# Interleaved column order for the layer-0 gate projection, the last `dn0b` quad sent through DRAM, and a split first load of x with a rearranged prologue on the tensor engine

A Trainium2 kernel in raw Bass, reviewed for correctness before it was run.

## The reference

~~~python
import math
import jax, jax.numpy as jnp
from jax import lax
import numpy as np
D_MODEL = 2048
BATCH = 1
SEQ = 256
DEPTH = 2
N_MIXERS = 2
PLE_DIM = 256
D_FF = ((8 * D_MODEL // 3 + 255) // 256) * 256
EPS = 1e-6
GM_WIDTH = D_MODEL
GM_CHUNK = 128
GM_HEAD_DIM = 128
GM_HEADS = GM_WIDTH // GM_HEAD_DIM
S5_WIDTH = D_MODEL
S5_GROUP = 16
S5_GROUPS = S5_WIDTH // S5_GROUP
S5_STATE = 64
DT_MIN = 1e-3
DT_MAX = 1e-1
N_A = (DEPTH + 1) // 2
N_B = DEPTH // 2
kernel_name = "hybrid_gmlp_s5_interleaved_trunk"
def _rms_norm(x, g):
    xf = x.astype(jnp.float32)
    y = xf * lax.rsqrt(jnp.mean(xf * xf, axis=-1, keepdims=True) + EPS)
    return (y * g.astype(jnp.float32)).astype(x.dtype)
def _layer_norm(x, g, b):
    xf = x.astype(jnp.float32)
    mu = jnp.mean(xf, axis=-1, keepdims=True)
    xc = xf - mu
    y = xc * lax.rsqrt(jnp.mean(xc * xc, axis=-1, keepdims=True) + EPS)
    return (y * g.astype(jnp.float32) + b.astype(jnp.float32)).astype(x.dtype)
def _gmlp_mixer(h, w_in, ln_g, ln_b, w_s, b_s, w_out):
    bsz, seq, _ = h.shape
    z = jax.nn.gelu(h @ w_in)
    u, v = jnp.split(z, 2, axis=-1)
    v = _layer_norm(v, ln_g, ln_b)
    vc = v.reshape(bsz, seq // GM_CHUNK, GM_CHUNK, GM_HEADS, GM_HEAD_DIM)
    causal = jnp.tril(jnp.ones((GM_CHUNK, GM_CHUNK), dtype=bool))
    w_causal = jnp.where(causal, w_s, jnp.zeros_like(w_s)).astype(v.dtype)
    sv = jnp.einsum('hts,bnshd->bnthd', w_causal, vc) + b_s.T[:, :, None].astype(v.dtype)
    return (u * sv.reshape(bsz, seq, GM_WIDTH)) @ w_out
def _lin_combine(left, right):
    a_l, b_l = left
    a_r, b_r = right
    return a_r * a_l, a_r * b_l + b_r
def _s5_mixer(h, w_in, a_re, a_im, log_dt, b_re, b_im, c_re, c_im, d, w_out):
    f32 = jnp.float32
    bsz, seq, _ = h.shape
    u = (h @ w_in).astype(f32)
    lam = lax.complex(a_re.astype(f32), a_im.astype(f32))
    dt = jnp.exp(log_dt.astype(f32))[:, None]
    lam_bar = jnp.exp(lam * dt)
    b_bar = ((lam_bar - 1.0) / lam)[..., None] * lax.complex(b_re.astype(f32), b_im.astype(f32))
    ug = u.reshape(bsz, seq, S5_GROUPS, S5_GROUP)
    bu = lax.complex(jnp.einsum('blgc,gpc->blgp', ug, jnp.real(b_bar)),
                     jnp.einsum('blgc,gpc->blgp', ug, jnp.imag(b_bar)))
    a = jnp.broadcast_to(lam_bar, (1, seq) + lam_bar.shape)
    _, s = lax.associative_scan(_lin_combine, (a, bu), axis=1)
    y = (jnp.einsum('blgp,gcp->blgc', jnp.real(s), c_re.astype(f32))
         - jnp.einsum('blgp,gcp->blgc', jnp.imag(s), c_im.astype(f32)))
    y = y.reshape(bsz, seq, S5_WIDTH) + d.astype(f32) * u
    g = jax.nn.gelu(y).astype(h.dtype)
    val, gate = jnp.split(g @ w_out, 2, axis=-1)
    return val * jax.nn.sigmoid(gate)
def _swiglu(h, w1, w3, w2):
    return (jax.nn.silu(h @ w1) * (h @ w3)) @ w2
def _normal(k, shape, scale):
    return jax.random.normal(k, shape, jnp.float32) * scale
def setup_inputs(seed: int = 0) -> dict:
    key = jax.random.key(seed)
    ks = jax.random.split(key, 32)
    D = D_MODEL
    x = _normal(ks[0], (BATCH, SEQ, D), 1.0)
    p = _normal(ks[1], (DEPTH, BATCH, SEQ, PLE_DIM), 1.0)
    norm_mix = 1.0 + _normal(ks[2], (DEPTH, D), 0.02)
    norm_ffn = 1.0 + _normal(ks[3], (DEPTH, D), 0.02)
    norm_ple = 1.0 + _normal(ks[4], (DEPTH, D), 0.02)
    norm_final = 1.0 + _normal(ks[5], (D,), 0.02)
    gm_w_in = _normal(ks[6], (N_A, D, 2 * GM_WIDTH), D ** -0.5)
    gm_ln_g = 1.0 + _normal(ks[7], (N_A, GM_WIDTH), 0.02)
    gm_ln_b = _normal(ks[8], (N_A, GM_WIDTH), 0.02)
    gm_w_s = _normal(ks[9], (N_A, GM_HEADS, GM_CHUNK, GM_CHUNK), GM_CHUNK ** -0.5)
    gm_b_s = 1.0 + _normal(ks[10], (N_A, GM_HEADS, GM_CHUNK), 0.02)
    gm_w_out = _normal(ks[11], (N_A, GM_WIDTH, D), GM_WIDTH ** -0.5)
    s5_w_in = _normal(ks[12], (N_B, D, S5_WIDTH), D ** -0.5)
    s5_a_re = -0.5 + _normal(ks[13], (N_B, S5_GROUPS, S5_STATE), 0.01)
    n_idx = jnp.arange(S5_STATE, dtype=jnp.float32)
    s5_a_im = math.pi * n_idx + _normal(ks[14], (N_B, S5_GROUPS, S5_STATE), 0.01)
    s5_log_dt = jax.random.uniform(ks[15], (N_B, S5_GROUPS), jnp.float32,
                                   math.log(DT_MIN), math.log(DT_MAX))
    b_scale = (S5_GROUP ** -0.5) / math.sqrt(2.0)
    s5_b_re = _normal(ks[16], (N_B, S5_GROUPS, S5_STATE, S5_GROUP), b_scale)
    s5_b_im = _normal(ks[17], (N_B, S5_GROUPS, S5_STATE, S5_GROUP), b_scale)
    c_scale = (S5_STATE ** -0.5) / math.sqrt(2.0)
    s5_c_re = _normal(ks[18], (N_B, S5_GROUPS, S5_GROUP, S5_STATE), c_scale)
    s5_c_im = _normal(ks[19], (N_B, S5_GROUPS, S5_GROUP, S5_STATE), c_scale)
    s5_d = _normal(ks[20], (N_B, S5_WIDTH), 1.0)
    s5_w_out = _normal(ks[21], (N_B, S5_WIDTH, 2 * D), S5_WIDTH ** -0.5)
    ffn_w1 = _normal(ks[22], (DEPTH, D, D_FF), D ** -0.5)
    ffn_w3 = _normal(ks[23], (DEPTH, D, D_FF), D ** -0.5)
    ffn_w2 = _normal(ks[24], (DEPTH, D_FF, D), D_FF ** -0.5)
    ple_w_gate = _normal(ks[25], (DEPTH, D, D), D ** -0.5)
    ple_w_proj = _normal(ks[26], (DEPTH, PLE_DIM, D), PLE_DIM ** -0.5)
    return {
        "x": x, "p": p,
        "norm_mix": norm_mix, "norm_ffn": norm_ffn, "norm_ple": norm_ple, "norm_final": norm_final,
        "gm_w_in": gm_w_in, "gm_ln_g": gm_ln_g, "gm_ln_b": gm_ln_b,
        "gm_w_s": gm_w_s, "gm_b_s": gm_b_s, "gm_w_out": gm_w_out,
        "s5_w_in": s5_w_in, "s5_a_re": s5_a_re, "s5_a_im": s5_a_im, "s5_log_dt": s5_log_dt,
        "s5_b_re": s5_b_re, "s5_b_im": s5_b_im, "s5_c_re": s5_c_re, "s5_c_im": s5_c_im,
        "s5_d": s5_d, "s5_w_out": s5_w_out,
        "ffn_w1": ffn_w1, "ffn_w3": ffn_w3, "ffn_w2": ffn_w2,
        "ple_w_gate": ple_w_gate, "ple_w_proj": ple_w_proj,
    }
def reference(x, p, norm_mix, norm_ffn, norm_ple, norm_final,
              gm_w_in, gm_ln_g, gm_ln_b, gm_w_s, gm_b_s, gm_w_out,
              s5_w_in, s5_a_re, s5_a_im, s5_log_dt, s5_b_re, s5_b_im, s5_c_re, s5_c_im,
              s5_d, s5_w_out,
              ffn_w1, ffn_w3, ffn_w2, ple_w_gate, ple_w_proj):
    for i in range(DEPTH):
        j = i // N_MIXERS
        h = _rms_norm(x, norm_mix[i])
        if i % N_MIXERS == 0:
            x = x + _gmlp_mixer(h, gm_w_in[j], gm_ln_g[j], gm_ln_b[j], gm_w_s[j], gm_b_s[j], gm_w_out[j])
        else:
            x = x + _s5_mixer(h, s5_w_in[j], s5_a_re[j], s5_a_im[j], s5_log_dt[j],
                              s5_b_re[j], s5_b_im[j], s5_c_re[j], s5_c_im[j], s5_d[j], s5_w_out[j])
        x = x + _swiglu(_rms_norm(x, norm_ffn[i]), ffn_w1[i], ffn_w3[i], ffn_w2[i])
        gate = jax.nn.sigmoid(_rms_norm(x, norm_ple[i]) @ ple_w_gate[i])
        x = x + gate * (p[i] @ ple_w_proj[i])
    return _rms_norm(x, norm_final)
_drawn_inputs = setup_inputs
def setup_inputs(seed=0):
    import zlib
    import numpy as np
    out = dict(_drawn_inputs(seed))
    spreads = {}
    factors = {'norm_mix': 3.339,
     'norm_ffn': 10.795,
     'norm_ple': 200.0,
     'norm_final': 20.744,
     'gm_ln_g': 26.571,
     'gm_ln_b': 26.836,
     'gm_b_s': 16.971,
     's5_a_re': 64.0,
     's5_a_im': 33.944,
     's5_log_dt': 36.312,
     's5_b_re': 47.936,
     's5_b_im': 47.072,
     's5_c_re': 47.592,
     's5_c_im': 47.248,
     'p': 5.743,
     's5_w_in': 3.991,
     's5_d': 3.992,
     's5_w_out': 3.512,
     'ple_w_gate': 8.0,
     'ple_w_proj': 5.743}
    for name, (base, spread) in spreads.items():
        noise = np.random.default_rng([zlib.crc32(name.encode()), seed]).standard_normal(out[name].shape)
        drawn = base * np.exp(spread * noise) if base else spread * noise
        out[name] = __import__('jax').numpy.asarray(drawn.astype(out[name].dtype))
    for name, factor in factors.items():
        out[name] = (out[name] * factor).astype(out[name].dtype)
    return out
~~~

## The kernel before

This version passed the check below.

Parts that the change does not touch are left out, as marked.

~~~python
import math
from contextlib import ExitStack
import concourse.bass as bass
from concourse import mybir
F32 = mybir.dt.float32
F32R = mybir.dt.float32r
I32 = mybir.dt.int32
ACT = mybir.ActivationFunctionType
ALU = mybir.AluOpType
AX = mybir.AxisListType
P = 128
TOK = 256
D = 2048
KB = D // P
DFF = 5632
NW = 512
QB = NW // P
NT = D // NW
TK = 2
RAWS = 7
HIS = 5
PLE = 256
EPS = 1e-6
HEADS = 16
FA, FB = 6, 5
GROUPS = 128
CH = 16
ST = 64
T = 8
NC = TOK // T
PAIRS = GROUPS // 2
QP = 4
GB = 8
DUOS = KB // 2
DP = 2 * QP
STAGES = [("v", NT, 8), ("us", NT, 8), ("out0", NT, 8),
          ("up0a", 2 * FA, 8), ("dn0a", NT, 2 * FA), ("up0b", 2 * FB, 8), ("dn0b", NT, 2 * FB), ("gate0", NT, 9),
          ("win", NT, 8), ("out1", 2 * NT, 8),
          ("up1a", 2 * FA, 8), ("dn1a", NT, 2 * FA), ("up1b", 2 * FB, 8), ("dn1b", NT, 2 * FB), ("gate1", NT, 9)]
PROJ_AT = 4
EARLY = [(n, j) for j in range(4) for n in (0, 1)] + [(2, j) for j in range(4)]
EARLY += [(n, j) for j in range(4, 8) for n in (0, 1, 2)]
PAIRED = ("up0a", "up1a", "gate1")
def paired(name, depth):
    late = [j for j in range(depth) if j >= depth - 2]
    if name == "gate1":
        early = [j for j in range(depth) if j < depth - 2]
        return [(0, j) for j in early] + [(1, j) for j in early if j != PROJ_AT] + [(n, j) for n in (0, 1) for j in late] + [(1, PROJ_AT)]
    return [(n, j) for n in (0, 1) for j in range(depth - 2)] + [(n, j) for n in (0, 1) for j in late]
def plan():
    order = []
    for name, cols, depth in STAGES:
        if name in PAIRED:
            order += [(name, n, j) for n, j in paired(name, depth)]
            order += [(name, n, j) for n in range(2, cols) for j in range(depth)]
        elif name == "out1":
            order += [(name, n, j) for n, j in EARLY]
            order += [(name, n, j) for n in range(3, cols) for j in range(depth)]
        else:
            order += [(name, n, j) for n in range(cols) for j in range(depth)]
    return order
ORDER = plan()
TILES = len(ORDER)
INDEX = {key: t for t, key in enumerate(ORDER)}
DEPTH_OF = {name: depth for name, _, depth in STAGES}
# ... lines 66 to 69 left out
def odd_up(stage, n):
    return stage[:2] == "up" and n % 2 == 1
def taken_by_dve(stage, n):
    return stage[:2] in ("dn",) or stage == "out0" or odd_up(stage, n)
COLUMNS = sorted(((end(s, n), s, n) for s, cols, _ in STAGES for n in range(cols)))
ACT_COUNT, Z_COUNT, X_COUNT = {}, {}, {}
for _, s_, n_ in COLUMNS:
    if not taken_by_dve(s_, n_):
        ACT_COUNT[s_, n_] = len(ACT_COUNT) + 1
    if s_ in ("us", "gate0", "gate1") or odd_up(s_, n_) or (s_ == "out1" and n_ % 2):
        Z_COUNT[s_, n_] = len(Z_COUNT) + 1
    if s_ in ("out0", "gate0", "gate1") or s_[:2] == "dn" or (s_ == "out1" and n_ % 2):
        X_COUNT[s_, n_] = len(X_COUNT) + 1
BANKS, OWNER = {}, {}
for s_, n_, j_ in ORDER:
    if j_ == 0:
        if (s_, n_) == ("out1", 2):
            BANKS[s_, n_] = 6
        else:
            c_ = len(OWNER)
            BANKS[s_, n_] = 2 * (c_ % 2)
            OWNER[c_] = (s_, n_)
TURN_OF = {key: c for c, key in OWNER.items()}
QUADS = [("x", n, n, 4 * n, 0, None, 4 + 2 * (n % 2)) for n in range(NT)]
def quads(stage, cols, block, row, after):
    for i, n in enumerate(cols):
        last = i == len(cols) - 1 and stage in ("us", "dn0b") or stage == "gate0"
        at = end(stage, n) + (after if last else 6 if row is None else 7)
        QUADS.append((stage, n, i, block + 4 * i, row, at, 4 if last else None))
quads("us", range(NT), 16, None, 2)
quads("out0", range(NT), 0, 2, 2)
quads("up0a", range(1, 2 * FA, 2), 16, None, 1)
quads("up0b", range(1, 2 * FB, 2), 16, None, 1)
quads("dn0b", range(NT), 0, 4, 1)
quads("gate0", range(NT), 24, 1, 2)
quads("out1", range(1, 2 * NT, 2), 24, 3, 2)
quads("up1a", range(1, 2 * FA, 2), 0, None, 1)
quads("up1b", range(1, 2 * FB, 2), 0, None, 1)
quads("dn1b", range(NT), 24, 5, 1)
FIRST_Q = {}
for i_, q_ in enumerate(QUADS):
    FIRST_Q.setdefault(q_[0], i_)
AFTER = {q_[5]: i_ for i_, q_ in enumerate(QUADS) if q_[5] is not None and q_[6] is not None}
BY_PE = [q for q in range(len(QUADS)) if QUADS[q][6] is not None]
MOVED = [q for q in range(len(QUADS)) if QUADS[q][6] is None]
MOVED_OF = {QUADS[q][0:2]: k for k, q in enumerate(MOVED)}
OUT_GOES = [QUADS[q][5] for q in MOVED]
COMES_IN = [QUADS[q][5] + 3 for q in MOVED]
def moved_before(stage, n):
    return sum(end(*QUADS[q][0:2]) < end(stage, n) for q in MOVED)
OPERAND = {"v": (0, "x"), "us": (0, "x"), "out0": (16, "us"), "up0a": (0, "out0"), "dn0a": (16, "up0a"),
           "up0b": (0, "out0"), "dn0b": (16, "up0b"), "gate0": (0, "dn0b"), "win": (24, "gate0"), "out1": (0, None),
           "up1a": (24, "out1"), "dn1a": (0, "up1a"), "up1b": (24, "out1"), "dn1b": (0, "up1b"), "gate1": (24, "dn1b")}
RMS = {"v": 0, "us": 0, "up0a": 1, "up0b": 1, "gate0": 2, "win": 3, "up1a": 4, "up1b": 4, "gate1": 5}
BUILD_A = [start("up0a", 2 * b) + 9 for b in range(FA)] + [start("dn0a", n) + 5 for n in range(NT)]
BUILD_A += [start("up0b", 2 * b) + 9 for b in range(FB)] + [start("dn0b") + 5]
BUILD_B = [t + 3 for t in BUILD_A]
CT_AT = start("out0") + 11
MIX_AT = [start("us", n - n % 2) + 6 for n in range(NT)]
MIX_BANK = [6, 4, 6, 4]
NORM_AT = [start("us", 0) + 1, start("us", 0) + 4, start("us", 1), start("us", 1) + 4]
SET_AT = start("v", 1) + 2
WT_AT = start("v", 2) + 2
PT1_AT = start("up1a") + 5
LAST = start("gate1", NT - 1)
DEEP = DEPTH_OF["gate1"]
PARTS = [(0, 0, NW), (1, 0, NW // 2), (1, NW // 2, NW)]
W0 = start("win")
U_AT = [W0 + 8 * n + 9 for n in range(NT)]
INTO_AT = [W0 + g for g in (16, 19, 24, 27, 32, 34, 40, 42)]
OUT_AT = [W0 + g for g in (20, 23, 28, 31, 36, 38, 44, 46)]
TAKEN_AT = [t + 1 for t in INTO_AT[:DUOS - 1]] + [INTO_AT[DUOS - 1] - 1]
LOW_AT = [t + 3 + (d == DUOS - 3) for d, t in enumerate(OUT_AT)]
OUT_BANK = [6] * (DUOS - 2) + [4, 4]
Y_AT = [t + 2 for t in OUT_AT]
DSET = [0, 1, 2, 0, 1, 0, 1, 0]
Y_HOME = [0, 0, 0, 0, 0, 1, 0, 1]
HIGH_AT = [t + (d == DUOS - 4) for d, t in enumerate(Y_AT)]
G0 = start("gate0")
TQ_AT = [(G0 + 1, G0 + 3), (G0 + 13, G0 + 15)]
TD_AT = [(G0 + 5, G0 + 7), (G0 + 18, G0 + 20), (W0, W0 + 2)]
TK_AT = [(G0 + 9, G0 + 11), (G0 + 22, G0 + 24), (W0 + 4, W0 + 6)]
TE_AT = [G0 + 12, G0 + 26]
# ... lines 153 to 165 left out
def trunk(nc, x, p, norm_mix, norm_ffn, norm_ple, norm_final, gm_w_in, gm_ln_g, gm_ln_b, gm_w_s, gm_b_s,
# ... lines 167 to 169 left out
    with ctx:
        def sem(name):
            return ctx.enter_context(nc.semaphore(name))
        KBYTE = 1024
        ARENA = 207 * KBYTE
        base = (nc.sbuf_base + 63) // 64 * 64
        arena = ctx.enter_context(nc.sbuf_tensor("arena", [P, ARENA // 4], F32))
# ... lines 177 to 186 left out
        X = place("X", [P, 2, D])
        op_at = top[0]
        OP = place("OP", [P, 40, 2 * TOK], F32R)
        raw_at = top[0]
        RAW = place("RAW", [P, RAWS, TK * NW])
        WLO = place("WLO", [P, RAWS, TK * NW], F32R, at=raw_at)
        WHI = place("WHI", [P, HIS, TK * NW], F32R)
        s_at = top[0]
        S = place("S", [P, 2, NW])
        z_at = top[0]
        Z = place("Z", [P, 2, NW])
        ZT = place("ZT", [P, 4, QB, 2, 32], at=s_at)
        HT = place("HT", [P, 4, QB, 2, 32], at=z_at)
        pt_at = top[0]
        PT = place("PT", [P, 2, 2 * TOK], F32R)
        IDENT = place("IDENT", [P, P])
        VEC = place("VEC", [P, 8, KB])
        RC = place("RC", [P, 7, 2])
        ROOT = place("ROOT", [P, 2])
        ROOTU = place("ROOTU", [P, 2])
        MS = place("MS", [P, 2])
        MSQ = place("MSQ", [P, 2])
        RHO = place("RHO", [P, PAIRS])
        STAT = place("STAT", [P, 2, 5 * 6])
        MV = place("MV", [P, 2, 2])
        LNR = place("LNR", [P, 2, 1])
        EPSB = place("EPSB", [P, 1])
        BSC = place("BSC", [P, HEADS])
        MASKC = place("MASKC", [P, CH])
        HALF = place("HALF", [P, 2])
# ... lines 217 to 227 left out
        WN = op_view("WN", [P, HEADS, P], 32)
        NAT = op_view("NAT", [P, P], 40)
        AN = op_view("AN", [PAIRS, 3, P], 41)
        LDN = op_view("LDN", [PAIRS, 2], 43)
        BS = op_view("BS", [HEADS, P], 43.5)
        PN = op_view("PN", [P, 2, PLE], 44)
        IOTA = op_view("IOTA", [P, 3, 32], 46)
        LG = op_view("LG", [P, 2, D], 64)
        V = f_view("V", [P, 2, D], 0)
        WT = f_view("WT", [P, HEADS, P], 16)
        LAMA = f_view("LAMA", [P, 2, PAIRS, T], 24)
        LAMD = f_view("LAMD", [P, 2, PAIRS, T], 28)
        PW = f_view("PW", [P, 18, PAIRS], 32)
        LP = f_view("LP", [P, 2, T + 1, PAIRS], 36.5)
        SCR = f_view("SCR", [P, 4, 4, PAIRS], 41.25)
        FAC = f_view("FAC", [P, 2, PAIRS], 46.5)
        TURN = f_view("TURN", [P, 2, PAIRS], 47)
        SA = f_view("SA", [P, 3, PAIRS], 47.5)
        PI = f_view("PI", [P, PAIRS], 48.25, I32)
        ROT = op_view("ROT", [P, 2, PAIRS, NC], 64)
        CN = f_view("CN", [P, 2, KB, ST], 0)
        CX = f_view("CX", [P, 2, 2, 2, KB, CH], 8)
        CT = f_view("CT", [P, QP, 2, KB, CH], 0)
        RA = f_view("RA", [P, 2, PAIRS // 2, NC // 2], 32)
        RB = f_view("RB", [P, 2, PAIRS // 2, NC // 2], 36)
        ROTP = f_view("ROTP", [P, 5, 2, PAIRS], 42)
        QT = f_view("QT", [P, QP, 2, CH, T], 16)
        DT = [f_view(f"DT{i}", [P, QP, 2, CH, T], (20, 8)[i]) for i in range(2)]
        QS = f_view("QS", [P, QP * 2, 4, 32], 32)
        TA = f_view("TA", [P, QP, CH, T], 36)
        TB = f_view("TB", [P, QP, CH, T], 38)
        EXPF = [f_view(f"EXPF{i}", [P, T * (CH * T + 1)], (40, 12)[i]) for i in range(2)]
        EXP = [x_[:, 0:T * CH * T].rearrange("p (j c i) -> p j c i", c=CH, i=T) for x_ in EXPF]
        EXPD = [x_[:, :].rearrange("p (j x) -> p j x", x=CH * T + 1) for x_ in EXPF]
        BBAR = f_view("BBAR", [P, 2, QP, CH], 44.125)
        BB = [f_view(f"BB{i}", [P, 2, QP, 2 * CH], (44.625, 47)[i]) for i in range(2)]
        DG = f_view("DG", [P, CH], 45.625)
        BRAW = f_view("BRAW", [P, 2, QP, CH], 46)
        TQ = [f_view(f"TQ{i}", [P, 2, QP, 2, P], 8 * i) for i in range(2)]
        TD = [f_view(f"TD{i}", [P, 2, QP, 2, P], 16 + 8 * i) for i in range(2)] + [op_view("TD2", [P, 2, QP, 2, P], 8)]
        TKK = [f_view(f"TK{i}", [P, 2, GB, P], 32 + 8 * i) for i in range(2)] + [op_view("TK2", [P, 2, GB, P], 16)]
        TE = [op_view(f"TE{i}", [P, 2, DP, NC], 32 + 2 * i) for i in range(2)]
        CA = op_view("CA", [P, 2, DP * NC], 36)
        CB = op_view("CB", [P, 2, DP * NC], 38)
        CV = op_view("CV", [P, 2, DP * NC], 40)
        SD = [op_view(f"SD{i}", [P, 2, DP, NC], 42 + 2 * i) for i in range(2)]
        RT = [op_view(f"RT{i}", [P, DP, NC], 46 + i) for i in range(2)]
        UT = place("UT", [P, 2, NW // 32, NC], at=pt_at)
        UP = [op_view(f"UP{i}", [P, 2, QB, QP, NC], 24 + 4 * i) for i in range(2)]
        YP = [place(f"YP{i}", [P, 2, T, 2, CH], at=(s_at, z_at)[i]) for i in range(2)]
        YG = place("YG", [P, 2, T, NC], at=s_at + 2 * KBYTE)
        VAL = f_view("VAL", [P, 2, NW], 0)
        GF = f_view("GF", [P, D], 0)
        ON = f_view("ON", [P, 2, D], 8)
        HIX = op_view("HIX", [P, DEEP, TK * NW], 0, F32R)
        LOX = [op_view("LOX0", [P, 3, TK * NW], 36, F32R), f_view("LOX1", [P, DEEP - 3, TK * NW], 24, F32R)]
        RAWX = [op_view("RAWX0", [P, 3, TK * NW], 36), f_view("RAWX1", [P, DEEP - 3, TK * NW], 24)]
        PS = ctx.enter_context(nc.psum_tensor("PS", [P, 8, NW], F32))
        tabq = nc.dram_tensor("tabq", (KB, P, QP * 2 * P), F32).ap()
        tabd = nc.dram_tensor("tabd", (KB, P, QP * 2 * P), F32).ap()
        tabk = nc.dram_tensor("tabk", (KB, P, T * P), F32).ap()
        tabe = nc.dram_tensor("tabe", (2, P, PAIRS * NC), F32).ap()
        ud = nc.dram_tensor("ud", (P, 2 * NW), F32).ap()
        cd = nc.dram_tensor("cd", (P, 4, 2 * KB * CH), F32).ap()
        zd = nc.dram_tensor("zd", (P, 2 * NW), F32).ap()
# ... lines 293 to 295 left out
        lo_ready = sem("lo_ready")
        split_used = sem("split_used")
        act_took = sem("act_took")
        z_ready = sem("z_ready")
        x_ready = sem("x_ready")
        turned = sem("turned")
        operand_hi = sem("operand_hi")
        operand_ready = sem("operand_ready")
        x_in = [sem(f"x_in{n}") for n in range(NT)]
        mix_in = sem("mix_in")
        vec_in = sem("vec_in")
        ident_ready = sem("ident_ready")
        vec_turned = sem("vec_turned")
        vec_ready = sem("vec_ready")
        ms_ready = sem("ms_ready")
        root_ready = sem("root_ready")
        rc_ready = sem("rc_ready")
        dve_chain = sem("dve_chain")
        pool_chain = sem("pool_chain")
# ... lines 315 to 380 left out
        block = ctx.enter_context(nc.Block())
        def acc(stage, n):
            b = BANKS[stage, n]
            return PS[:, b:b + 2, :]
# ... lines 385 to 403 left out
        def weight_of(stage, n, j):
            layer = int(stage[2]) if stage[:2] in ("up", "dn") else None
            if stage == "v":
                return gm_w_in[0], 2 * j, D + NW * n
            if stage == "us":
                return gm_w_in[0], 2 * j, NW * n
            if stage == "out0":
# ... lines 411 to 424 left out
        def _(sp):
            done = [0]
            def load():
                t = done[0]
                w, k, col = weight_of(*ORDER[t])
                if t >= LAST:
                    sp.wait_ge(split_used, end("dn1b", NT - 1))
                elif t >= RAWS:
                    sp.wait_ge(split_used, t - (RAWS - 1))
                sp.dma_start(raw_of(t).rearrange("p (k n) -> p k n", k=TK),
                             w.rearrange("(k p) n -> p k n", p=P)[:, k:k + TK, col:col + NW]).then_inc(raw_sem(t), 16)
                done[0] += 1
            def move_out(k):
# ... lines 438 to 444 left out
            def loads_to(t):
                while done[0] <= min(t, TILES - 1):
                    load()
                    for k in range(len(MOVED)):
                        if done[0] - 1 == OUT_GOES[k]:
                            move_out(k)
                        if done[0] - 1 == COMES_IN[k]:
                            move_in(k)
            def load_x(n):
                sp.dma_start(X[:, :, NW * n:NW * n + NW],
                             x[0].rearrange("(h p) d -> p h d", p=P)[:, :, NW * n:NW * n + NW]).then_inc(x_in[n], 16)
            load_x(0)
            load()
            load_x(1)
            load()
            load()
            load_x(2)
            load()
            load_x(3)
            rows = 2 * KB
            for v in (norm_ffn, norm_ple, norm_final, s5_d):
                v = v.rearrange("(k p) -> k p", p=P) if len(v.shape) == 1 else v.rearrange("l (k p) -> (l k) p", p=P)
                sp.dma_start(NAT[rows:rows + v.shape[0], :], v).then_inc(vec_in, 16)
                rows += v.shape[0]
# ... lines 469 to 505 left out
            for i in range(4):
# ... lines 507 to 509 left out
                for h in range(2):
                    for a in range(2):
                        sp.dma_start(ROOTU[32 * i + 16 * a:32 * i + 16 * a + 16, h:h + 1],
                                     ROOT[4 * h + i:P:8, a:a + 1]).then_inc(root_in, 16)
            loads_to(start("up1a") + 4)
            sp.dma_start(PN[:, :, :], p[1, 0].rearrange("(h p) d -> p h d", p=P)).then_inc(p1_in, 16)
            loads_to(start("gate1") + 4)
# ... lines 517 to 525 left out
        def _(pool):
            step = Chain(pool, pool_chain)
            G_ = nc.gpsimd
            pool.wait_ge(x_in[1], 16)
            pool.dma_start(AN[:, 0, :], s5_a_re[0].rearrange("(q g) s -> q (g s)", g=2)).then_inc(s5_in, 16)
            pool.dma_start(AN[:, 1, :], s5_a_im[0].rearrange("(q g) s -> q (g s)", g=2)).then_inc(s5_in, 16)
            pool.dma_start(LDN[:, :], s5_log_dt[0].rearrange("(q g) -> q g", g=2)).then_inc(s5_in, 16)
            pool.dma_start(BS[:, :], gm_b_s[0]).then_inc(s5_in, 16)
            pool.wait_ge(x_in[NT - 1], 16)
            pool.dma_start(PN[:, :, :], p[0, 0].rearrange("(h p) d -> p h d", p=P)).then_inc(p_in, 16)
            pool.dma_start(WN[:, :, :], gm_w_s[0].rearrange("h t s -> t h s")).then_inc(ws_in, 16)
# ... lines 537 to 577 left out
            for b in range(KB):
# ... lines 579 to 607 left out
                if b == 0:
                    pool.wait_ge(ct_ready, 64)
                    pool.wait_ge(split_used, start("up0a") + 12)
                    step(G_.memset(EXP[1][:, :, :, :], 0.0))
                c = lambda ri: CT[:, :, ri, b, :].unsqueeze(3).to_broadcast(shape)
# ... lines 613 to 620 left out
            def decay(d):
                G_.tensor_copy(RT[d % 2][:, :, 1:NC],
                               RHO[:, DP * d:DP * d + DP].unsqueeze(2).to_broadcast([P, DP, NC - 1])).then_inc(rt_ready, 1)
            pool.wait_ge(split_used, end("dn0b", NT - 1))
            for i in range(2):
                G_.memset(RT[i][:, :, 0:1], 0.0)
# ... lines 627 to 664 left out
            for n in range(NT - 1):
                f = slice(NW * n, NW * n + NW)
                pool.wait_ge(x_ready, X_COUNT["gate1", n])
                G_.tensor_tensor(ON[:, :, f], X[:, :, f], GF[:, f].unsqueeze(1).to_broadcast([P, 2, NW]), ALU.mult).then_inc(xg_ready, 1)
        @block.scalar
        def _(act):
            A_ = nc.scalar
# ... lines 672 to 681 left out
            def until(t):
                while done[0] < t + HIS - 1:
                    section()
            def high(q, halves=(0, 1)):
                stage, n, _, block_, row, _, bank = QUADS[q]
                if bank is None:
# ... lines 688 to 710 left out
            def quad_of(stage, n, hook):
                q = FIRST_Q[stage] + n
                until(QUADS[q][5] + (QUADS[q][6] is not None))
                high(q)
            def take(stage, n, dst, func, scaled=True):
                if scaled:
                    act.wait_ge(rc_ready, RMS[stage] + 1)
# ... lines 718 to 929 left out
        def _(dve):
            step = Chain(dve, dve_chain)
            V_ = nc.vector
# ... lines 933 to 940 left out
            def until(t):
                while done[0] < t + HIS - 1:
                    section()
            def low(q, halves=(0, 1)):
                stage, n, _, block_, row, _, bank = QUADS[q]
                for h in halves:
# ... lines 947 to 975 left out
            def quad_of(stage, n, hook):
                q = FIRST_Q[stage] + n
                until(QUADS[q][5] + (2 if QUADS[q][6] is not None else 0))
                low(q)
            def free_z(stage, n):
# ... lines 981 to 1006 left out
            step(V_.tensor_tensor_scan(IOTA[:, 1, :], IOTA[:, 0, :], IOTA[:, 0, :], 0.0, ALU.mult, ALU.add))
            V_.memset(IDENT[:, :], 0.0)
            step(V_.transpose(IOTA[:, 2, :], IOTA[:, 1, :]))
            for i in range(4):
                r = slice(32 * i, 32 * i + 32)
                last = V_.tensor_tensor(IDENT[r, r], IOTA[r, 1, :], IOTA[r, 2, :], ALU.is_equal)
            last.then_inc(ident_ready, 1)
            V_.memset(EPSB[:, :], EPS)
# ... lines 1015 to 1022 left out
            low(1)
            section()
            section()
            low(2)
            section()
            section()
            low(3)
            for n in range(NT):
                section()
                dve.wait_ge(x_in[n], 16)
                stats(n, X)
            moments()
            dve.wait_ge(s5_in, 64)
            V_.tensor_copy(AN[:, 2, :].rearrange("q (g s) -> q g s", g=2),
                           LDN[:, :].unsqueeze(2).to_broadcast([PAIRS, 2, ST])).then_inc(ldt_spread, 1)
            until(start("v", 1))
            dve.wait_ge(ident_ready, 1)
            V_.tensor_reduce(MASKC[:, :], IDENT[:, :].rearrange("p (a c) -> p c a", c=CH), AX.X, ALU.add)
            reciprocal(0)
            stats_of_v = [0]
# ... lines 1043 to 1045 left out
            def pause():
                section()
                if stats_of_v[0] < NT - 1 and done[0] >= end("v", stats_of_v[0]) + HIS:
                    v_stats(stats_of_v[0])
                    stats_of_v[0] += 1
# ... lines 1051 to 1058 left out
            W = lambda i: PW[:, i, :]
# ... lines 1060 to 1064 left out
            def stt(o, a, s, b, op0, op1):
                step(V_.scalar_tensor_tensor(o, a, s, b, op0, op1))
            def exponential(dst, src, minus_one):
                c, k, r, q = W(10), W(11), W(12), W(13)
                ts(c, src, -88.5, 89.0, ALU.max, ALU.min)
# ... lines 1070 to 1081 left out
                if minus_one:
                    ts(c, two_k, -1.0, 0.0, ALU.add, ALU.add)
                    tt(dst, q, c, ALU.add)
                else:
                    tt(dst, q, two_k, ALU.add)
            a_re, a_im, dt = SA[:, 0, :], SA[:, 1, :], SA[:, 2, :]
            exponential(dt, dt, False)
# ... lines 1089 to 1173 left out
            for n in range(NT):
# ... lines 1175 to 1180 left out
                until(end("us", n))
                dve.wait_ge(act_took, ACT_COUNT["us", n])
                dve.wait_ge(mixed, n + 1)
                free_z("us", n)
# ... lines 1185 to 1193 left out
            def add_acc(stage, n):
                until(end(stage, n))
                dve.wait_ge(split_used, end(stage, n))
                xq = X[:, :, NW * n:NW * n + NW]
                V_.tensor_tensor(xq, xq, acc(stage, n), ALU.add).then_inc(x_ready, 1)
            def turn_c():
                until(CT_AT)
# ... lines 1201 to 1365 left out
            V_.tensor_tensor(PT[:, :, TOK:2 * TOK], PS[:, 7, :].rearrange("p (k t) -> p k t", t=TOK),
                             PT[:, :, 0:TOK].bitcast(F32), ALU.subtract).then_inc(pt_ready, 1)
            ups("up1a", FA)
            for n in range(NT):
                add_acc("dn1a", n)
            ups("up1b", FB)
            residuals("dn1b", 5)
            for n in range(NT - 1):
                until(end("gate1", n) + (2 if n == NT - 2 else 0))
                gated("gate1", n, PS[:, 6:8, :])
            until(TILES)
            for i, (th, c0, c1) in enumerate(PARTS):
                f = slice(3 * NW + c0, 3 * NW + c1)
                chunk = 6 * (NT - 1 + (c0 > 0))
                dve.wait_ge(half_s, i + 1)
# ... lines 1381 to 1391 left out
                V_.reciprocal(RC[:, 6, th:th + 1], ROOT[:, th:th + 1]).then_inc(rc_ready, 1)
                dve.wait_ge(rc_ready, 7 + th)
                if th:
                    dve.wait_ge(xg_ready, NT - 1)
                    V_.tensor_scalar(ON[:, 1, D // 2:3 * NW + c0], ON[:, 1, D // 2:3 * NW + c0], RC[:, 6, 1:2], None, ALU.mult)
                V_.scalar_tensor_tensor(ON[:, th, f], X[:, th, f], RC[:, 6, th:th + 1], GF[:, f], ALU.mult, ALU.mult).then_inc(on_v, 1)
        @block.tensor
        def _(pe):
            T_ = nc.tensor
            def tile(t, dst, block_, first, last_one, between=None):
                pe.wait_ge(hi_ready, t + 1)
                for kk in range(TK):
                    f = slice(NW * kk, NW * kk + NW)
                    for part in range(2):
                        for th in range(2):
                            x_part = OP_of(block_ + kk)[:, TOK * part + P * th:TOK * part + P * th + P]
                            T_.matmul(dst[:, th, :], x_part, hi_of(t)[:, f], start=first and kk == 0 and part == 0, stop=False)
                if between is not None:
                    turn(between)
                pe.wait_ge(lo_ready, t + 1)
                for kk in range(TK):
                    f = slice(NW * kk, NW * kk + NW)
                    for th in range(2):
                        hi = OP_of(block_ + kk)[:, P * th:P * th + P]
                        last = T_.matmul(dst[:, th, :], hi, lo_of(t)[:, f], start=False, stop=last_one and kk == TK - 1)
                last.then_inc(split_used, 1)
            def OP_of(k):
                return PT[:, k - 100, :] if k >= 100 else OP[:, k, :]
            def turn(q):
                stage, n, i, _, row, _, bank = QUADS[q]
                if stage == "x":
                    pe.wait_ge(x_in[n], 16)
                    if n >= 2:
                        pe.wait_ge(operand_ready, 2 * (q - 1))
                else:
                    pe.wait_ge(operand_ready, 2 * q)
                    if stage == "out1":
                        pe.wait_ge(yp_ready, DUOS)
                    if row is None:
                        pe.wait_ge(z_ready, Z_COUNT[stage, n])
                    else:
                        pe.wait_ge(x_ready, X_COUNT[stage, n])
                for m in range(QB):
                    for th in range(2):
                        src = Z[:, th, P * m:P * m + P] if row is None else X[:, th, NW * i + P * m:NW * i + P * m + P]
                        at = TOK * (m % 2) + P * th
                        last = T_.transpose(PS[:, bank + m // 2, at:at + P], src, IDENT[:, :])
                    if m % 2:
                        last.then_inc(turned, 1)
            def operands(source, k):
                q = FIRST_Q[source] + k // 2
                by_tokens = QUADS[q][4] is None and QUADS[q][6] is None
                return 2 * q + (2 if by_tokens else k % 2 + 1)
            def free(stage, n):
                c = TURN_OF.get((stage, n))
                if c is None or c < 2:
                    return
                s, m = OWNER[c - 2]
                if not taken_by_dve(s, m):
                    pe.wait_ge(act_took, ACT_COUNT[s, m])
                elif odd_up(s, m):
# ... lines 1453 to 1455 left out
            def set_up():
# ... lines 1457 to 1459 left out
                for i in range(3):
                    T_.transpose(PS[:, 6, PAIRS * i:PAIRS * i + PAIRS], AN[:, i, :], IDENT[0:PAIRS, 0:PAIRS])
                pe.wait_ge(vec_in, 16 * 4)
                T_.transpose(PS[:, 6, 2 * P:3 * P], NAT[:, :], IDENT[:, :])
                T_.transpose(PS[:, 6, 3 * PAIRS:3 * PAIRS + HEADS], BS[:, :], IDENT[0:HEADS, 0:HEADS]).then_inc(set_done, 1)
            def turn_p(layer):
                pe.wait_ge(p1_in if layer else p_in, 16)
                if layer:
                    pe.wait_ge(act_took, ACT_COUNT["out1", 2])
                for f in range(2):
                    for th in range(2):
                        at = TOK * f + P * th
                        last = T_.transpose(PS[:, 7, at:at + P], PN[:, th, P * f:P * f + P], IDENT[:, :])
                last.then_inc(p_turned, 1)
            def turn_ws(i):
# ... lines 1475 to 1479 left out
                for h in range(8):
                    last = T_.transpose(PS[:, 6 - 2 * i + h // 4, P * (h % 4):P * (h % 4) + P], WN[:, 8 * i + h, :], IDENT[:, :])
                last.then_inc(wt_done, 1)
            def mix(n):
# ... lines 1484 to 1486 left out
                else:
                    pe.wait_ge(z_ready, Z_COUNT["us", n - 2])
                for th in range(2):
                    for m in range(QB):
                        h = QB * n + m
                        last = T_.matmul(PS[:, MIX_BANK[n] + th, P * m:P * m + P], WT[:, h, :], V[:, th, P * h:P * h + P], start=True, stop=True)
                last.then_inc(mixed, 1)
            def taps(pair):
# ... lines 1495 to 1497 left out
                for b in (pair, pair + 1):
                    f = slice(P * (b % 2), P * (b % 2) + P)
                    for ri in range(2):
                        for k in range(QP):
                            last = T_.matmul(PS[32 * k:32 * k + 32, 6, f], BB[b % 2][:, ri, k, :],
                                             DT[b % 2][:, k, ri, :, :].rearrange("p c j -> p (c j)"), start=(ri == 0), stop=(ri == 1),
                                             skip_group_check=True)
                last.then_inc(taps_done, 1)
            def hooks(t):
                if t in AFTER:
                    turn(AFTER[t])
            def run(stage, cols, other=None):
                depth = DEPTH_OF[stage]
                block_, source = OPERAND[stage]
                gate = stage[:4] == "gate"
                for t in range(start(stage), TILES):
                    name, n, j = ORDER[t]
                    if name != stage or n not in cols:
                        continue
                    if j == 0:
                        free(stage, n)
                    if gate and j == PROJ_AT:
                        pe.wait_ge(pt_ready, int(stage[4]) + 1)
                        if n:
                            pe.wait_ge(z_ready, Z_COUNT[stage, n - 1])
                        tile(t, PS[:, 6:8, :], 100, True, True)
                    else:
                        k = j - (gate and j > PROJ_AT)
                        if n == 0:
                            pe.wait_ge(operand_ready, operands(source, k))
                        tile(t, acc(stage, n), block_ + TK * k, j == 0, j == depth - 1, between=1 if t == 0 else None)
                    hooks(t)
                    if other is not None:
                        other(t)
            pe.wait_ge(ident_ready, 1)
            for _ in range(12):
                T_.transpose(PS[:, 3, 0:P], IDENT[:, :], IDENT[:, :])
            pe.wait_ge(mix_in, 16)
            T_.transpose(PS[:, 0, 0:2 * KB], NAT[0:2 * KB, :], IDENT[0:2 * KB, 0:2 * KB]).then_inc(vec_turned, 1)
            turn(0)
            def prologue(t):
                if t in (1, 2):
                    turn(t + 1)
            run("v", range(1), prologue)
            def first_layer(t):
                if t == SET_AT:
                    set_up()
                    turn_p(0)
                if t == WT_AT:
                    turn_ws(0)
                    turn_ws(1)
# ... lines 1549 to 1551 left out
            run("v", range(1, NT), first_layer)
            for stage in ("us", "out0"):
                run(stage, range(NT), first_layer)
            def build(t):
                for b in range(1, KB, 2):
                    if t == BUILD_B[b]:
                        taps(b - 1)
            for stage, cols in (("up0a", 2 * FA), ("dn0a", NT), ("up0b", 2 * FB), ("dn0b", NT)):
                run(stage, range(cols), build)
            pe.wait_ge(exp_ready, KB)
            run("gate0", range(NT))
            def into_states(d):
                n, i = d // 2, d % 2
# ... lines 1565 to 1568 left out
                for bl in range(2):
                    for q in range(QP):
                        at = ST * (QP * bl + q)
                        for g in range(2):
                            for half in range(2):
                                state = ST * g + 32 * half
                                last = T_.matmul(PS[state:state + 32, 4 + i, at:at + ST], UP[n % 2][:, g, 2 * i + bl, q, :],
                                                 TQ[i][:, bl, q, :, state:state + 32], start=True, stop=True)
                last.then_inc(in_done, 1)
            def out_of_states(d):
# ... lines 1579 to 1586 left out
                for bl in range(2):
                    f = slice(P * bl, P * bl + P)
                    for g in range(2):
                        for q in range(QP):
                            T_.matmul(PS[NC * q:NC * q + NC, bank + g, f], UP[n % 2][:, g, 2 * i + bl, q, :],
                                      TKK[tab][:, bl, 2 * q + g, :], start=(bl == 0), stop=False, skip_group_check=True)
                for bl in range(2):
# ... lines 1594 to 1601 left out
            for t in range(W0, INDEX["out1", 2, 7] + 1):
# ... lines 1603 to 1607 left out
                if n == 0 and stage == "win":
                    pe.wait_ge(operand_ready, operands("gate0", j))
                if n == 0 and stage == "out1":
                    pe.wait_ge(y_ready, j + 1)
# ... lines 1612 to 1631 left out
            for th, c0, c1 in PARTS:
                for j in range(DEEP):
                    t = LAST + j
                    if j == PROJ_AT and th == 0:
                        pe.wait_ge(z_ready, Z_COUNT["gate1", NT - 2])
                    if th == 0:
                        pe.wait_ge(lo_ready, t + 1)
# ... lines 1639 to 1649 left out
INPUTS = ["x", "p", "norm_mix", "norm_ffn", "norm_ple", "norm_final", "gm_w_in", "gm_ln_g", "gm_ln_b", "gm_w_s", "gm_b_s",
          "gm_w_out", "s5_w_in", "s5_a_re", "s5_a_im", "s5_log_dt", "s5_b_re", "s5_b_im", "s5_c_re", "s5_c_im", "s5_d",
          "s5_w_out", "ffn_w1", "ffn_w3", "ffn_w2", "ple_w_gate", "ple_w_proj"]
def kernel(**inputs):
# ... lines 1654 to 1658 left out
    for name in INPUTS:
        a = np.ascontiguousarray(inputs[name])
        arrays[f"in_{name}"] = a
        args.append(nc.dram_tensor(f"in_{name}", a.shape, mybir.dt.from_np(a.dtype), kind="ExternalInput").ap())
    args.append(nc.dram_tensor("out", (1, TOK, D), F32, kind="ExternalOutput").ap())
# ... lines 1664 to 1666 left out
~~~

## The change

The change gives `gate0` the paired tile order that `gate1` already uses, so the tiles that need the last residual quad come later. That slack lets the fourth `dn0b` quad be transposed through the DMA route like its siblings, so it no longer costs tensor-engine transposes. The first 512 columns of x are loaded as two halves with their own semaphores, so transposing starts as soon as the first half lands. The warm-up transposes are redistributed around that wait, and the second quad's turn moves to after tile 0.

~~~diff
--- before.py
+++ after.py
@@ -39,12 +39,12 @@
           ("up1a", 2 * FA, 8), ("dn1a", NT, 2 * FA), ("up1b", 2 * FB, 8), ("dn1b", NT, 2 * FB), ("gate1", NT, 9)]
 PROJ_AT = 4
 EARLY = [(n, j) for j in range(4) for n in (0, 1)] + [(2, j) for j in range(4)]
 EARLY += [(n, j) for j in range(4, 8) for n in (0, 1, 2)]
-PAIRED = ("up0a", "up1a", "gate1")
+PAIRED = ("up0a", "gate0", "up1a", "gate1")
 def paired(name, depth):
     late = [j for j in range(depth) if j >= depth - 2]
-    if name == "gate1":
+    if name in ("gate0", "gate1"):
         early = [j for j in range(depth) if j < depth - 2]
         return [(0, j) for j in early] + [(1, j) for j in early if j != PROJ_AT] + [(n, j) for n in (0, 1) for j in late] + [(1, PROJ_AT)]
     return [(n, j) for n in (0, 1) for j in range(depth - 2)] + [(n, j) for n in (0, 1) for j in late]
 def plan():
@@ -92,9 +92,9 @@
 TURN_OF = {key: c for c, key in OWNER.items()}
 QUADS = [("x", n, n, 4 * n, 0, None, 4 + 2 * (n % 2)) for n in range(NT)]
 def quads(stage, cols, block, row, after):
     for i, n in enumerate(cols):
-        last = i == len(cols) - 1 and stage in ("us", "dn0b") or stage == "gate0"
+        last = i == len(cols) - 1 and stage in ("us",) or stage == "gate0"
         at = end(stage, n) + (after if last else 6 if row is None else 7)
         QUADS.append((stage, n, i, block + 4 * i, row, at, 4 if last else None))
 quads("us", range(NT), 16, None, 2)
 quads("out0", range(NT), 0, 2, 2)
@@ -301,8 +301,9 @@
         turned = sem("turned")
         operand_hi = sem("operand_hi")
         operand_ready = sem("operand_ready")
         x_in = [sem(f"x_in{n}") for n in range(NT)]
+        x_first = sem("x_first")
         mix_in = sem("mix_in")
         vec_in = sem("vec_in")
         ident_ready = sem("ident_ready")
         vec_turned = sem("vec_turned")
@@ -452,12 +453,16 @@
                             move_in(k)
             def load_x(n):
                 sp.dma_start(X[:, :, NW * n:NW * n + NW],
                              x[0].rearrange("(h p) d -> p h d", p=P)[:, :, NW * n:NW * n + NW]).then_inc(x_in[n], 16)
-            load_x(0)
+            def load_first(h):
+                c = slice(NW // 2 * h, NW // 2 * h + NW // 2)
+                sp.dma_start(X[:, :, c], x[0].rearrange("(h p) d -> p h d", p=P)[:, :, c]).then_inc((x_first, x_in[0])[h], 16)
+            load_first(0)
+            load()
+            load_first(1)
             load()
             load_x(1)
-            load()
             load()
             load_x(2)
             load()
             load_x(3)
@@ -1028,8 +1033,10 @@
             section()
             low(3)
             for n in range(NT):
                 section()
+                if n == 0:
+                    dve.wait_ge(x_first, 16)
                 dve.wait_ge(x_in[n], 16)
                 stats(n, X)
             moments()
             dve.wait_ge(s5_in, 64)
@@ -1397,18 +1404,16 @@
                 V_.scalar_tensor_tensor(ON[:, th, f], X[:, th, f], RC[:, 6, th:th + 1], GF[:, f], ALU.mult, ALU.mult).then_inc(on_v, 1)
         @block.tensor
         def _(pe):
             T_ = nc.tensor
-            def tile(t, dst, block_, first, last_one, between=None):
+            def tile(t, dst, block_, first, last_one):
                 pe.wait_ge(hi_ready, t + 1)
                 for kk in range(TK):
                     f = slice(NW * kk, NW * kk + NW)
                     for part in range(2):
                         for th in range(2):
                             x_part = OP_of(block_ + kk)[:, TOK * part + P * th:TOK * part + P * th + P]
                             T_.matmul(dst[:, th, :], x_part, hi_of(t)[:, f], start=first and kk == 0 and part == 0, stop=False)
-                if between is not None:
-                    turn(between)
                 pe.wait_ge(lo_ready, t + 1)
                 for kk in range(TK):
                     f = slice(NW * kk, NW * kk + NW)
                     for th in range(2):
@@ -1416,12 +1421,12 @@
                         last = T_.matmul(dst[:, th, :], hi, lo_of(t)[:, f], start=False, stop=last_one and kk == TK - 1)
                 last.then_inc(split_used, 1)
             def OP_of(k):
                 return PT[:, k - 100, :] if k >= 100 else OP[:, k, :]
-            def turn(q):
+            def turn(q, halves=(0, 1)):
                 stage, n, i, _, row, _, bank = QUADS[q]
                 if stage == "x":
-                    pe.wait_ge(x_in[n], 16)
+                    pe.wait_ge(x_first if n == 0 and halves == (0,) else x_in[n], 16)
                     if n >= 2:
                         pe.wait_ge(operand_ready, 2 * (q - 1))
                 else:
                     pe.wait_ge(operand_ready, 2 * q)
@@ -1430,9 +1435,9 @@
                     if row is None:
                         pe.wait_ge(z_ready, Z_COUNT[stage, n])
                     else:
                         pe.wait_ge(x_ready, X_COUNT[stage, n])
-                for m in range(QB):
+                for m in [2 * h + e for h in halves for e in range(2)]:
                     for th in range(2):
                         src = Z[:, th, P * m:P * m + P] if row is None else X[:, th, NW * i + P * m:NW * i + P * m + P]
                         at = TOK * (m % 2) + P * th
                         last = T_.transpose(PS[:, bank + m // 2, at:at + P], src, IDENT[:, :])
@@ -1524,20 +1529,23 @@
                     else:
                         k = j - (gate and j > PROJ_AT)
                         if n == 0:
                             pe.wait_ge(operand_ready, operands(source, k))
-                        tile(t, acc(stage, n), block_ + TK * k, j == 0, j == depth - 1, between=1 if t == 0 else None)
+                        tile(t, acc(stage, n), block_ + TK * k, j == 0, j == depth - 1)
                     hooks(t)
                     if other is not None:
                         other(t)
             pe.wait_ge(ident_ready, 1)
-            for _ in range(12):
+            for _ in range(6):
                 T_.transpose(PS[:, 3, 0:P], IDENT[:, :], IDENT[:, :])
             pe.wait_ge(mix_in, 16)
             T_.transpose(PS[:, 0, 0:2 * KB], NAT[0:2 * KB, :], IDENT[0:2 * KB, 0:2 * KB]).then_inc(vec_turned, 1)
-            turn(0)
+            turn(0, (0,))
+            for _ in range(4):
+                T_.transpose(PS[:, 3, 0:P], IDENT[:, :], IDENT[:, :])
+            turn(0, (1,))
             def prologue(t):
-                if t in (1, 2):
+                if t in (0, 1, 2):
                     turn(t + 1)
             run("v", range(1), prologue)
             def first_layer(t):
                 if t == SET_AT:
~~~

## The check

The check is the build for the chip, then a run in the instruction-level simulator with its race detector on. The run must end, and the outputs must be finite and agree with the reference within bounds. The ways it can end:

A. it passes
B. a data race: two accesses to the same memory (SBUF, PSUM or DRAM) that nothing orders, a PSUM bank conflict among them
C. a semaphore race: a wait that different increments can meet, or an increment or clear that is not ordered with a wait and can change what the wait sees
D. deadlock or hang: instructions wait on each other for ever, whether the build finds the cycle, the simulator stops, or the run times out
E. NaN or inf turns up in an output or on the way
F. wrong values: finite, but they differ from the reference by more than the check allows
G. a read of memory that was never written or still holds another tile's data, or an access out of bounds
H. the build refuses the kernel: no space, an operand or instruction that the hardware rules do not allow, or a check of the builder such as low-precision accumulation
I. the chip stops the program with an error

## The review, before the run

**Tile order of gate0.** With depth 9, `paired` gives these offsets from G0:
- (0,0..6) at 0–6 and (1,0,1,2,3,5,6) at 7–12
- (0,7) at 13, (0,8) at 14, (1,7) at 15, (1,8) at 16, (1,4) at 17

Columns 2 and 3 keep their places, so G0 and W0 = G0+36 do not move. `end` is not shown. It must already cope with a trailing (1,4), because `gate1` uses that order. The ends become G0+15 and G0+18.

**Last dn0b quad.** Its bank is now None and its time is end+7 = G0+7.
- SP sends it out after loading tile G0+7, which needs tile G0 done. It comes back after load G0+10, which needs tile G0+3 done.
- ACT's `until(G0+7)` runs sections through G0+10. With five hi slots that needs tile G0+5 done.
- The quad feeds k=6,7, that is j=7,8, first at G0+13. Tiles 0–12 need only quads 0–2 or PT, so no cycle forms.
- `out0`→`up0a` and `dn1b`→`gate1` already have this shape.
- `BY_PE`, `MOVED`, `MOVED_OF`, `OUT_GOES` and `moved_before` are all recomputed from `QUADS`.

**ZT/HT over S/Z.** The staging views share S and Z. The gate0 column 0 sigmoid now comes after G0+15, while the quad is consumed around section G0+10. In program order ACT's `high` and DVE's `low` still precede the gate work.

**Projection banks 6–7.** (1,4) at G0+17 waits `Z_COUNT[stage, n - 1]`. DVE's gate0 column 0 work needs sections through G0+18, hence tile G0+13 done. PE reaches G0+16 without that product. This margin is smaller than before but positive.

**Accumulator banks.** Columns 0 and 1 are open together but own opposite bank pairs through `2 * (c_ % 2)`. The Trainium skill's PSUM page warns about two groups sharing a bank, and these do not. `free("gate0", 1)` now runs at G0+7 and waits for `dn0b` 3 in X, which DVE adds after section G0+3. Column 2 waits for ACT to take column 0.

**gate0 turns.** They fall at G0+17, G0+20, G0+29 and W0+2, all unique in `AFTER`, in banks 4–5.
- `pe.wait_ge(operand_ready, 2 * q)` ensures that earlier quads have drained.
- At G0+17 the turn needs column 0 in X, produced before PE blocks.
- DVE's `low` for it runs after section G0+22, which needs tile G0+17 done. The split_used increment precedes the turn, so this closes.

**Split x load.** Each half has its own semaphore, raised by 16 by one DMA, so no count is shared.
- `turn(0, (0,))` reads columns 0–255 after `x_first`. The second half waits `x_in[0]`.
- DVE's statistics wait on both, which also orders its later writes of X. Moved DMAs inherit that through `zt_ready`.
- The two turns still raise `turned` twice.
- SP still issues four weight loads and all of x.

**Warm-up transposes.** The four extra ones write bank 3, which only PE touches before `v` column 1.

**turn(1) after tile 0.** It used to come before `pe.wait_ge(lo_ready, t + 1)`. Now PE needs lo of tile 0 first. If DVE ran `low(1)` before its first `section()`, the two would wait on each other. The visible cadence is `low(1)`, two sections, `low(2)`, two sections, `low(3)`. Together with the `halves` argument, which no visible call uses, this points to `low(0)` halves interleaved with sections 0 and 1 in the omitted lines. Turns 2 and 3 are unchanged.

**Numerics.** The projection has its own banks, and the k order inside each accumulation is unchanged.

**Least trust.** The omitted DVE prologue before `low(1)`, and any omitted line that still treats the last `dn0b` quad as a PE quad or waits on `x_in[0]` alone for all of column block 0. Nothing visible does either.

Chances: A 78%, B 5%, C 2%, D 9%, E 1%, F 2%, G 1%, H 1%, I 1%.

Forecast: A

## The result

The version passed the check.

## An earlier try

An earlier version of this change failed with a semaphore race:

~~~text
SemaphoreRace: PE (I-9249) waits for semaphore $125 x_in0 >= 16, which can be met by SP (I-147) (incremented it to 16) and also by SP (I-149) (incremented it to 32): on hardware the wait may pass after either.
~~~

From that version to this one:

~~~diff
--- before.py
+++ after.py
@@ -296,18 +296,19 @@
         lo_ready = sem("lo_ready")
         split_used = sem("split_used")
         act_took = sem("act_took")
         z_ready = sem("z_ready")
         x_ready = sem("x_ready")
         turned = sem("turned")
         operand_hi = sem("operand_hi")
         operand_ready = sem("operand_ready")
         x_in = [sem(f"x_in{n}") for n in range(NT)]
+        x_first = sem("x_first")
         mix_in = sem("mix_in")
         vec_in = sem("vec_in")
         ident_ready = sem("ident_ready")
         vec_turned = sem("vec_turned")
         vec_ready = sem("vec_ready")
         ms_ready = sem("ms_ready")
         root_ready = sem("root_ready")
         rc_ready = sem("rc_ready")
         dve_chain = sem("dve_chain")
@@ -449,19 +450,19 @@
                         if done[0] - 1 == OUT_GOES[k]:
                             move_out(k)
                         if done[0] - 1 == COMES_IN[k]:
                             move_in(k)
             def load_x(n):
                 sp.dma_start(X[:, :, NW * n:NW * n + NW],
                              x[0].rearrange("(h p) d -> p h d", p=P)[:, :, NW * n:NW * n + NW]).then_inc(x_in[n], 16)
             def load_first(h):
                 c = slice(NW // 2 * h, NW // 2 * h + NW // 2)
-                sp.dma_start(X[:, :, c], x[0].rearrange("(h p) d -> p h d", p=P)[:, :, c]).then_inc(x_in[0], 16)
+                sp.dma_start(X[:, :, c], x[0].rearrange("(h p) d -> p h d", p=P)[:, :, c]).then_inc((x_first, x_in[0])[h], 16)
             load_first(0)
             load()
             load_first(1)
             load()
             load_x(1)
             load()
             load_x(2)
             load()
             load_x(3)
@@ -1027,19 +1028,21 @@
             low(1)
             section()
             section()
             low(2)
             section()
             section()
             low(3)
             for n in range(NT):
                 section()
-                dve.wait_ge(x_in[n], 16 * (1 + (n == 0)))
+                if n == 0:
+                    dve.wait_ge(x_first, 16)
+                dve.wait_ge(x_in[n], 16)
                 stats(n, X)
             moments()
             dve.wait_ge(s5_in, 64)
             V_.tensor_copy(AN[:, 2, :].rearrange("q (g s) -> q g s", g=2),
                            LDN[:, :].unsqueeze(2).to_broadcast([PAIRS, 2, ST])).then_inc(ldt_spread, 1)
             until(start("v", 1))
             dve.wait_ge(ident_ready, 1)
             V_.tensor_reduce(MASKC[:, :], IDENT[:, :].rearrange("p (a c) -> p c a", c=CH), AX.X, ALU.add)
             reciprocal(0)
@@ -1416,19 +1419,19 @@
                     for th in range(2):
                         hi = OP_of(block_ + kk)[:, P * th:P * th + P]
                         last = T_.matmul(dst[:, th, :], hi, lo_of(t)[:, f], start=False, stop=last_one and kk == TK - 1)
                 last.then_inc(split_used, 1)
             def OP_of(k):
                 return PT[:, k - 100, :] if k >= 100 else OP[:, k, :]
             def turn(q, halves=(0, 1)):
                 stage, n, i, _, row, _, bank = QUADS[q]
                 if stage == "x":
-                    pe.wait_ge(x_in[n], 16 * (1 + (n == 0 and 1 in halves)))
+                    pe.wait_ge(x_first if n == 0 and halves == (0,) else x_in[n], 16)
                     if n >= 2:
                         pe.wait_ge(operand_ready, 2 * (q - 1))
                 else:
                     pe.wait_ge(operand_ready, 2 * q)
                     if stage == "out1":
                         pe.wait_ge(yp_ready, DUOS)
                     if row is None:
                         pe.wait_ge(z_ready, Z_COUNT[stage, n])
                     else:
~~~

## Which parts matter

Each of these was run through the same check:

- the change without its part at lines 1032 to 1401 (from `dve.wait_ge(x_in[n], 16)`) of the kernel before: passed the check

## Why

**The split load of x is what the runs decide.** In the earlier try both half loads raised `x_in[0]` by 16. PE waited for 16 before the first half, `turn(0, (0,))`. The tool reported that `x_in0 >= 16` "can be met by SP (I-147) (incremented it to 16) and also by SP (I-149) (incremented it to 32)".

A shared count of 16 cannot say which half arrived. The Trainium skill's page "DMA: Bandwidth & Descriptors" agrees. Engines finish independently, so increments of two DMAs in flight on one semaphore can mix, and a wait can pass before its data has landed.

This version raises `(x_first, x_in[0])[h]`. Each of the two semaphores gets 16 from exactly one DMA. PE waits with `x_first if n == 0 and halves == (0,) else x_in[n]`.

**The columns and counts agree with that.** Half `h` loads columns 256h to 256h+255. Half `h` of `turn(0, ...)` covers m = 2h and 2h+1, which are the same columns. It writes bank 4 for h = 0 and bank 5 for h = 1. Each half raises `turned` once, so quad 0 still gives two. `turn(0, (1,))` waits only `x_in[0]`, but its columns belong to that load alone.

**DVE's extra wait is not needed for the check.** The run without lines 1032 to 1401 drops `dve.wait_ge(x_first, 16)`. By line count it otherwise restores only the unused `between=None` parameter of `tile`. It passed. `stats(0, X)`, whose body is omitted, should still read columns 0–255, so in the check something else orders that read. The likely chain is PE's wait on `x_first`, then `turned`, then DVE's work on quad 0. DVE's end of that chain is in omitted lines.

**Quad 1 after tile 0.** `turn(1)` used to sit inside tile 0, before `pe.wait_ge(lo_ready, t + 1)`. Now PE completes tile 0, including that wait, and then reaches `turn(1)` through `prologue`. If DVE had to process quad 1 before splitting tile 0, DVE would wait for PE's transposes and PE for DVE's `lo_ready`. The run ended, so that order does not occur. The lines before `low(1)` are omitted.

**The projection tile in `gate0`.** Column 0 is at offsets 0–6, 13 and 14. Column 1 is at 7–12, 15 and 16, with (1,4) at 17. That tile waits `Z_COUNT[stage, n - 1]`, which follows the end of column 0. By then all nine tiles of column 0 are issued. Dropping `if j != PROJ_AT` from the early list would put (1,4) before (0,7) and (0,8). PE would then wait for a product that needs PE's own later tiles (not run).

**The moved `dn0b` quad.** SP sends it out after load G0+7 and brings it in after load G0+10. With seven raw slots those loads need `split_used` of G0+1 and G0+4. PE first needs the quad at G0+13, for k = 6. In `run`, only tiles with `n == 0` wait on `operand_ready`. This suffices because (0,7) and (0,8) precede (1,7) and (1,8). Swapping the two columns there would read the operands without that wait (not run).

**Two open accumulators.** Columns 0 and 1 take consecutive entries of `OWNER`, so `2 * (c_ % 2)` puts them in different bank pairs. `free("gate0", 1)` looks up `dn0b` column 3 as the earlier owner; its wait for that column's consumer is in omitted lines.

**Not settled.** No run separates the `gate0` order from the moved quad, or changes the prologue alone. The bodies of `end`, `move_out`, `high` and `low` are not fully shown.

## On a chip

The pass does not show that the new order or the rearranged warm-up saves time. The Trainium skill's page "TensorE: Matmul & The Clock Gate" says transposes do not count as busy in the same way for the clock gate, so the value of the ten warm-up transposes is open. That each half of x has landed when its semaphore reaches 16 rests on the code's separate semaphores and the DMA page named above.

## The review in hindsight

The forecast was right. The deciding step for the split load was "Each half has its own semaphore, raised by 16 by one DMA, so no count is shared." That is the property the earlier try lacked, and the tool refused that try for it.

The offsets of the `gate0` order, the projection's wait and the path of the moved quad were worked out with numbers, and the pass is consistent with them. The review also named the prologue before `low(1)` as the place to trust least, and stated the condition under which PE and DVE would wait on each other.

One step is right as written, but one of the waits it names is not needed for the check: "DVE's statistics wait on both, which also orders its later writes of X." The run without the `x_first` wait on DVE still passed, so that wait is not what the check depends on for the first half. Since PE's transposes of that half already wait on `x_first`, DVE's use of their result was a candidate for the same ordering.

## What to carry to other kernels

When one load is split into two DMAs, give each part its own semaphore if any reader waits for only one part. A count shared between DMAs in flight does not say which one has landed. Then check that each reader's slice matches the part whose semaphore it waits on. When leaving out a wait changes nothing in the check, look for what already orders the access, such as a chain through another engine, before calling the wait essential or removing it.
